# Early top-16 selection for four steps of each even portion, kept in an idle score slot, with the convolution taps spread anew

A Trainium2 kernel in raw Bass, reviewed for correctness before it was run.

## The reference

~~~python
import math
import jax, jax.numpy as jnp
from jax import lax
import numpy as np
D_MODEL = 1024
BATCH = 1
SEQ = 256
DEPTH = 2
DEC_BATCH = 8
DEC_SEQ = 4
PAST_LEN = 2048
PAGE_SIZE = 128
CHUNK = 128
A_GROUPS = 8
A_GROUP_DIM = 128
D_A = A_GROUPS * A_GROUP_DIM
D_B = D_MODEL
CONV_W = 31
N_MEM = 256
M_HEADS = 4
M_HEAD_DIM = 256
D_M = M_HEADS * M_HEAD_DIM
PEER_HEADS = 8
PEER_KEY_DIM = 128
PEER_HALF = PEER_KEY_DIM // 2
N_KEYS = 128
N_EXPERTS = N_KEYS * N_KEYS
PEER_TOPK = 16
PEER_BLOCK = 256
EPS = 1e-6
SPLITS = [D_A, 2 * D_A, 2 * D_A + D_B, 2 * D_A + 2 * D_B, 2 * D_A + 2 * D_B + D_M,
          2 * D_A + 2 * D_B + D_M + D_MODEL, 2 * D_A + 2 * D_B + D_M + 2 * D_MODEL]
D_IN = 2 * D_A + 2 * D_B + D_M + 3 * D_MODEL
kernel_name = 'hybrid_sgu_conformer_peer_decoder_step'
def _rmsnorm(x, g):
    xf = x.astype(jnp.float32)
    y = xf * lax.rsqrt(jnp.mean(xf * xf, axis=-1, keepdims=True) + EPS)
    return (y * g.astype(jnp.float32)).astype(x.dtype)
def _layernorm(x, g, b):
    xf = x.astype(jnp.float32)
    mu = jnp.mean(xf, axis=-1, keepdims=True)
    var = jnp.mean(jnp.square(xf - mu), axis=-1, keepdims=True)
    y = (xf - mu) * lax.rsqrt(var + EPS)
    return (y * g.astype(jnp.float32) + b.astype(jnp.float32)).astype(x.dtype)
def _spatial_gate(u, v, ws, bs, ln_g, ln_b):
    n, t, _ = u.shape
    L = min(t, CHUNK)
    nc = t // L
    vn = _layernorm(v, ln_g, ln_b)
    vc = vn.reshape(n, nc, L, A_GROUPS, A_GROUP_DIM)
    w = jnp.tril(ws[:, :L, :L])
    s = jnp.einsum('gts,ncsgd->nctgd', w, vc) + bs[:, :L].T[None, None, :, :, None]
    return u * s.reshape(n, t, D_A), vn
def _causal_depthwise(x_ext, w, b):
    y = lax.conv_general_dilated(x_ext, w[:, None, :], (1,), 'VALID',
                                 dimension_numbers=('NWC', 'WIO', 'NWC'),
                                 feature_group_count=x_ext.shape[-1])
    return y + b
def _mem_attend(q, mk, mv):
    n, t, _ = q.shape
    qh = q.reshape(n, t, M_HEADS, M_HEAD_DIM)
    s = jnp.einsum('nthd,nmhd->nhtm', qh, mk).astype(jnp.float32) * (M_HEAD_DIM ** -0.5)
    p = jax.nn.softmax(s, axis=-1).astype(q.dtype)
    o = jnp.einsum('nhtm,nmhd->nthd', p, mv)
    return o.reshape(n, t, D_M)
def _mixing_sublayer(x, mem_k, mem_v, conv_past, w):
    xn = _rmsnorm(x, w['norm_mix_g'])
    h = xn @ w['w_in']
    u_a, v_a, val_b, gate_b, q_m, gl_a, gl_b, gl_m = jnp.split(h, SPLITS, axis=-1)
    y_a, vn = _spatial_gate(jax.nn.gelu(u_a, approximate=False), jax.nn.gelu(v_a, approximate=False),
                            w['a_ws'], w['a_bs'], w['a_ln_g'], w['a_ln_b'])
    glu = val_b * jax.nn.sigmoid(gate_b)
    ext = jnp.concatenate([conv_past, glu], axis=1)
    new_conv = ext[:, -(CONV_W - 1):]
    c = _causal_depthwise(ext, w['b_conv_w'], w['b_conv_b'])
    y_b = jax.nn.silu(_layernorm(c, w['b_ln_g'], w['b_ln_b']))
    y_m = _mem_attend(q_m, mem_k, mem_v)
    merged = (jax.nn.sigmoid(gl_a) * (y_a @ w['w_o_a'])
              + jax.nn.sigmoid(gl_b) * (y_b @ w['w_o_b'])
              + jax.nn.sigmoid(gl_m) * (y_m @ w['w_o_m']))
    return x + merged @ w['w_out'], vn, new_conv
def _peer(xn, wq, keys, u_tab, v_tab):
    n, t, d = xn.shape
    n_tok = n * t
    n_blk = -(-n_tok // PEER_BLOCK)
    pad = n_blk * PEER_BLOCK - n_tok
    xt = jnp.pad(xn.reshape(n_tok, d), ((0, pad), (0, 0))).reshape(n_blk, PEER_BLOCK, d)
    def block(xb):
        q = (xb @ wq).reshape(PEER_BLOCK, PEER_HEADS, 2, PEER_HALF)
        s = jnp.einsum('bhpk,hpnk->bhpn', q, keys)
        v1, i1 = lax.top_k(s[:, :, 0], PEER_TOPK)
        v2, i2 = lax.top_k(s[:, :, 1], PEER_TOPK)
        cand = (v1[..., :, None] + v2[..., None, :]).reshape(PEER_BLOCK, PEER_HEADS, PEER_TOPK * PEER_TOPK)
        cv, ci = lax.top_k(cand, PEER_TOPK)
        e1 = jnp.take_along_axis(i1, ci // PEER_TOPK, axis=-1)
        e2 = jnp.take_along_axis(i2, ci % PEER_TOPK, axis=-1)
        eid = e1 * N_KEYS + e2
        g = jax.nn.softmax(cv.astype(jnp.float32), axis=-1).astype(xb.dtype)
        hid = jax.nn.gelu(jnp.einsum('bd,bhkd->bhk', xb, u_tab[eid]), approximate=False)
        return jnp.einsum('bhk,bhkd->bd', g * hid, v_tab[eid])
    y = lax.map(block, xt)
    return y.reshape(n_blk * PEER_BLOCK, d)[:n_tok].reshape(n, t, d)
def setup_inputs(seed: int = 0) -> dict:
    key = jax.random.key(seed)
    ks = iter(jax.random.split(key, 40))
    f32 = jnp.float32
    def nrm(shape, scale):
        return jax.random.normal(next(ks), shape, f32) * scale
    def gain(shape):
        return 1.0 + 0.05 * jax.random.normal(next(ks), shape, f32)
    return {
        'x_prompt': nrm((BATCH, SEQ, D_MODEL), 1.0),
        'x_sample': nrm((DEC_BATCH, DEC_SEQ, D_MODEL), 1.0),
        'mem_prompt': nrm((BATCH, N_MEM, D_MODEL), 1.0),
        'cache_mem_k': nrm((DEPTH, DEC_BATCH, N_MEM, M_HEADS, M_HEAD_DIM), 1.0),
        'cache_mem_v': nrm((DEPTH, DEC_BATCH, N_MEM, M_HEADS, M_HEAD_DIM), 1.0),
        'state_conv': nrm((DEPTH, DEC_BATCH, CONV_W - 1, D_B), 0.5),
        'norm_mix_g': gain((DEPTH, D_MODEL)),
        'w_in': nrm((DEPTH, D_MODEL, D_IN), D_MODEL ** -0.5),
        'a_ln_g': gain((DEPTH, D_A)),
        'a_ln_b': nrm((DEPTH, D_A), 0.02),
        'a_ws': nrm((DEPTH, A_GROUPS, CHUNK, CHUNK), 0.5 * CHUNK ** -0.5),
        'a_bs': gain((DEPTH, A_GROUPS, CHUNK)),
        'b_conv_w': nrm((DEPTH, CONV_W, D_B), CONV_W ** -0.5),
        'b_conv_b': nrm((DEPTH, D_B), 0.02),
        'b_ln_g': gain((DEPTH, D_B)),
        'b_ln_b': nrm((DEPTH, D_B), 0.02),
        'mem_norm_g': gain((DEPTH, D_MODEL)),
        'w_mem_k': nrm((DEPTH, D_MODEL, D_M), D_MODEL ** -0.5),
        'w_mem_v': nrm((DEPTH, D_MODEL, D_M), D_MODEL ** -0.5),
        'w_o_a': nrm((DEPTH, D_A, D_MODEL), D_A ** -0.5),
        'w_o_b': nrm((DEPTH, D_B, D_MODEL), D_B ** -0.5),
        'w_o_m': nrm((DEPTH, D_M, D_MODEL), D_M ** -0.5),
        'w_out': nrm((DEPTH, D_MODEL, D_MODEL), 0.5 * D_MODEL ** -0.5),
        'norm_ffn_g': gain((DEPTH, D_MODEL)),
        'peer_wq': nrm((DEPTH, D_MODEL, PEER_HEADS * PEER_KEY_DIM), D_MODEL ** -0.5),
        'peer_keys': nrm((DEPTH, PEER_HEADS, 2, N_KEYS, PEER_HALF), PEER_HALF ** -0.5),
        'peer_u': nrm((DEPTH, N_EXPERTS, D_MODEL), D_MODEL ** -0.5),
        'peer_v': nrm((DEPTH, N_EXPERTS, D_MODEL), (PEER_HEADS * PEER_TOPK) ** -0.5),
        'final_norm_g': gain((D_MODEL,)),
    }
def reference(x_prompt, x_sample, mem_prompt, cache_mem_k, cache_mem_v, state_conv,
              norm_mix_g, w_in, a_ln_g, a_ln_b, a_ws, a_bs, b_conv_w, b_conv_b, b_ln_g, b_ln_b,
              mem_norm_g, w_mem_k, w_mem_v, w_o_a, w_o_b, w_o_m, w_out,
              norm_ffn_g, peer_wq, peer_keys, peer_u, peer_v, final_norm_g):
    xp, xs = x_prompt, x_sample
    n_p, n_mem = mem_prompt.shape[0], mem_prompt.shape[1]
    mk_p, mv_p, conv_p, conv_s, chunk_v_s = [], [], [], [], []
    for l in range(DEPTH):
        lw = {'norm_mix_g': norm_mix_g[l], 'w_in': w_in[l], 'a_ln_g': a_ln_g[l], 'a_ln_b': a_ln_b[l],
              'a_ws': a_ws[l], 'a_bs': a_bs[l], 'b_conv_w': b_conv_w[l], 'b_conv_b': b_conv_b[l],
              'b_ln_g': b_ln_g[l], 'b_ln_b': b_ln_b[l], 'w_o_a': w_o_a[l], 'w_o_b': w_o_b[l],
              'w_o_m': w_o_m[l], 'w_out': w_out[l]}
        mem_n = _rmsnorm(mem_prompt, mem_norm_g[l])
        kp = (mem_n @ w_mem_k[l]).reshape(n_p, n_mem, M_HEADS, M_HEAD_DIM)
        vp = (mem_n @ w_mem_v[l]).reshape(n_p, n_mem, M_HEADS, M_HEAD_DIM)
        zero_past = jnp.zeros((xp.shape[0], CONV_W - 1, D_B), xp.dtype)
        xp, _, cp = _mixing_sublayer(xp, kp, vp, zero_past, lw)
        xp = xp + _peer(_rmsnorm(xp, norm_ffn_g[l]), peer_wq[l], peer_keys[l], peer_u[l], peer_v[l])
        xs, vns, cs = _mixing_sublayer(xs, cache_mem_k[l], cache_mem_v[l], state_conv[l], lw)
        xs = xs + _peer(_rmsnorm(xs, norm_ffn_g[l]), peer_wq[l], peer_keys[l], peer_u[l], peer_v[l])
        mk_p.append(kp)
        mv_p.append(vp)
        conv_p.append(cp)
        conv_s.append(cs)
        chunk_v_s.append(vns)
    y_prompt = _rmsnorm(xp, final_norm_g)
    y_sample = _rmsnorm(xs, final_norm_g)
    new_mem_k_prompt = jnp.stack(mk_p)
    new_mem_v_prompt = jnp.stack(mv_p)
    new_conv_prompt = jnp.stack(conv_p)
    new_conv_sample = jnp.stack(conv_s)
    new_chunk_v_sample = jnp.stack(chunk_v_s)
    return (y_prompt, y_sample, new_mem_k_prompt, new_mem_v_prompt, new_conv_prompt, new_conv_sample, new_chunk_v_sample)
_drawn_inputs = setup_inputs
def setup_inputs(seed=0):
    import zlib
    import numpy as np
    out = dict(_drawn_inputs(seed))
    spreads = {}
    factors = {'a_ln_b': 2.787,
     'a_bs': 4.172,
     'b_conv_b': 4.812,
     'b_ln_g': 3.731,
     'b_ln_b': 8.0,
     'norm_ffn_g': 3.812}
    for name, (base, spread) in spreads.items():
        noise = np.random.default_rng([zlib.crc32(name.encode()), seed]).standard_normal(out[name].shape)
        drawn = base * np.exp(spread * noise) if base else spread * noise
        out[name] = __import__('jax').numpy.asarray(drawn.astype(out[name].dtype))
    for name, factor in factors.items():
        out[name] = (out[name] * factor).astype(out[name].dtype)
    return out
~~~

## The kernel before

This version passed the check below.

Parts that the change does not touch are left out, as marked.

~~~python
from contextlib import ExitStack
import numpy as np
import concourse.bass as bass
from concourse import mybir
F32 = mybir.dt.float32
U32 = mybir.dt.uint32
ALU = mybir.AluOpType
ACT = mybir.ActivationFunctionType
AX = mybir.AxisListType
P = 128
DEPTH = 2
D = 1024
KB = D // P
T_S = 32
NSEQ, DSEQ = 8, 4
TILES = 3
CONV_W = 31
PAST = CONV_W - 1
M = 256
HEADS, HD = 4, 256
EPS = 1e-6
PH, NK, TOPK = 8, 128, 16
NEXP = NK * NK
NEG = -3.0e38
PORTIONS = 2 * DEPTH
COLS = (P, P + T_S)
TB = ((0,), (1, 2))
NORMED = ((0,), (1,), (0,), (1, 2))
GROUPS = (4, 5)
STEPS = (8, 10)
FIRST = [sum(STEPS[i % 2] for i in range(m)) for m in range(PORTIONS + 1)]
NSTEP = FIRST[PORTIONS]
PAIRS = 8
SLOTS = 5
SCORE_SLOTS = 9
def slot(t):
    return t if t < 3 else (0, 3, 1, 2, 4)[(t - 3) % SLOTS]
def uses(t):
    return sum(slot(i) == slot(t) for i in range(t))
def holder(t):
    return next((i for i in range(t - 1, -1, -1) if slot(i) == slot(t)), None)
GROUP = []
for _m in range(PORTIONS):
    _t = [(2, P, 0)] if _m % 2 else []
    _t += [(_m % 2, 32 * _j, 32 * _j) for _j in range(4)]
    GROUP += [(_m,) + _g for _g in _t]
CACHED = (0, 3)
def items(m):
    if m % 2 == 0:
        kinds = [("glu", 0, 8), ("mk", 0, 1), ("q", 0, 1), ("mk", 1, 2), ("q", 1, 2), ("mk", 2, 3), ("q", 2, 3), ("mk", 3, 4),
                 ("mv", 0, 1), ("q", 3, 4), ("mv", 1, 4), ("va", 0, 4)]
    else:
        kinds = [("glu", 0, 8), ("q", 0, 4), ("va", 0, 3)]
        kinds += [("ck", 0, 8), ("va", 3, 4), ("cv", 0, 8)] if m in CACHED else [("va", 3, 4)]
    kinds += [("mg", 0, 8), ("ua", 0, 4), ("mg", 8, 24), ("out", 0, 4), ("wq", 0, 2), ("keys", 0, 1), ("wq", 2, 4)]
    return [(m, k, i) for k, a, b in kinds for i in range(a, b)]
EARLY = [(1, "glu", i) for i in range(4)]
KEPT = [("va", 3)]
HALF_KEPT = ("va", 2)
ITEMS = [it for m in range(PORTIONS) for it in items(m) if it not in EARLY and it[1] != "keys" and it[1:] not in KEPT]
ITEM = {it: n for n, it in enumerate(ITEMS)}
RING = 4
WKIND = [("glu", 8), ("mk", 4), ("mv", 4), ("q", 4), ("va", 4), ("ua", 4), ("mg", 24), ("mw", 24), ("out", 4), ("wq", 4)]
GATE, OWN = (0, 4, 8, 10, 16, 18), (2, 6, 12, 14, 20, 22)
WROW = {}
# ... lines 66 to 68 left out
NW = len(WROW)
PER = dict(
# ... lines 71 to 83 left out
SAMPLE = dict(seq_zero=1, qz=1, pe_sk=8, nm_s=2, pexp_s=2, p_s=2, pe_pts=2, pz=2, pe_so=8, osel=1, pe_ot=1, o_s=1)
OWN_PER = (dict(score=STEPS[0] - 1, xnt=9, sq=2, ms=2, rt=2, xrow=2, pe_xt=3, pe_ffn=0, pe_xt2=4, xnt2=4, **SAMPLE),
           dict(sq=1, ms=1, rt=1, xrow=1, pe_xt=2, xnt=2, **{_k: 0 for _k in SAMPLE}), {}, {})
RUN = ("ids", "cmax", "gexp", "scaled", "dots", "gel", "diag", "v_used", "xrep", "xadd")
# ... lines 88 to 96 left out
def parts(m):
    p = m % 2
    h, across = (3.6, 4.4)[p], (3.5, 4.8)[p]
    kv = 6.9
    def some(name, cost, *numbers):
        return [(f"{name}{i}", cost) for i in numbers]
    def S(i):
# ... lines 104 to 123 left out
    if p == 0:
        def some_wide(name, *numbers):
            return some(name, 3.9, *numbers)
        out += some_wide("gt", 0) + some_wide("pr", 0) + [("lng", 1.8)] + some_wide("gt", 1) + [("lnb", 1.8)] + some_wide("pr", 1)
# ... lines 128 to 137 left out
PLACE = []
# ... lines 139 to 145 left out
LEAD, TAIL = 2, 10
DENSE = ("glu", "mk", "mv", "q", "O", "va", "ua", "sg", "mg", "gt", "pr", "mt", "out")
TURN = []
# ... lines 149 to 172 left out
def build(nc, x_in, consts_in, mem_in, cache_in, state_in, w_in, small_in, vecs_in, fing_in, ws_in, wss_in,
          keys_in, uv_in, y_out, memk_out, memv_out, convp_out, convs_out, vn_out):
    with ExitStack() as ctx:
        def sb(name, shape, dt=F32):
            return ctx.enter_context(nc.sbuf_tensor(name, shape, dt))
        def sem(name):
            return ctx.enter_context(nc.semaphore(name))
        S = {name: sem("s_" + name) for name in tuple(PER) + RUN}
# ... lines 181 to 216 left out
        BS, LN_G, LN_B, FFN_G = (slice(32 * i, 32 * i + KB) for i in range(4))
# ... lines 218 to 294 left out
        bank = [ctx.enter_context(nc.psum_tensor(f"bank{i}", [P, 512], F32)) for i in range(8)]
# ... lines 296 to 307 left out
        ROWS = (P, T_S)
# ... lines 309 to 334 left out
        def _(sp):
# ... lines 336 to 393 left out
            for m in range(PORTIONS):
# ... lines 395 to 403 left out
                for n, it in enumerate(items(m)):
# ... lines 405 to 439 left out
                    if m == 0 and (kind, i) == ("mk", 1):
                        for to, rows in ((ln_rows[0], LN_G), (ln_rows[1], LN_B), (bs_rows, BS)):
                            sp.dma_start(to, vecs_in[rows, :].rearrange("k c -> (k c)").unsqueeze(0).to_broadcast([P, D])).then_inc(
                                spread_landed, 16)
                        sp.dma_start(ffn_row, vecs_in[FFN_G, :].rearrange("k c -> (k c)").unsqueeze(0).to_broadcast([P, D])).then_inc(row_landed, 16)
                    if p == 0 and (kind, i) == ("out", 0):
                        sp.wait_ge(S["pe_sgu"], at("pe_sgu", m + 1, 0))
# ... lines 447 to 453 left out
                    if p and (kind, i) == ("ua", 1):
                        sp.wait_ge(S["ln_done"], at("ln_done", m, 2))
                        sp.dma_start(vn_out[T_S * l:T_S * (l + 1), :], vn[1]).then_inc(vn_stored, 16)
            sp.wait_ge(S["pe_sc"], at("pe_sc", PORTIONS, 0))
            sp.dma_start(fing, fing_in).then_inc(fing_landed, 16)
            sp.wait_ge(y_rows, 1)
# ... lines 460 to 472 left out
        def _(pool):
            def gather(t):
# ... lines 475 to 485 left out
                if t == PAIRS * NSTEP - 1:
                    for half in range(2):
                        for i in range(2):
                            nc.gpsimd.indirect_dma_start(
                                out=uvbuf[2 * b + i][:, D * half:D * (half + 1)], out_offset=None, in_=uv_in.rearrange("e (h d) -> (e h) d", h=2),
                                in_offset=bass.IndirectOffsetOnAxis(ap=ids_last[:, 2 * half + i:2 * half + i + 1], axis=0),
                            ).then_inc(u_landed if half == 0 else (first_landed, uv_landed[b])[i], 16)
                    return
                for i in range(2):
# ... lines 495 to 499 left out
            def mixing(m):
# ... lines 501 to 503 left out
                if m:
                    pool.wait_ge(S["conv"], at("conv", m, 0))
                if p == 0:
                    if m:
# ... lines 508 to 553 left out
        def _(act):
# ... lines 555 to 571 left out
            def mixing(m):
# ... lines 573 to 811 left out
                    r = ROWS[i]
                    act.wait_ge(S["xo"], at("xo", m, 4))
                    A(xnf[i], x[0:r, t], ACT.Square, "sq_f", accum=ssq[0:r, t:t + 1])
                for i, t in enumerate(tiles):
                    r = ROWS[i]
                    act.wait_ge(S["ms_f"], at("ms_f", m, i + 1))
                    A(rt[0:r, t:t + 1], msq[0:r, t:t + 1], ACT.Sqrt, "rt_f")
                yield place["tr2"]
                for i in range(2 if m else 0):
                    act.wait_ge(S["pe_xt2"], at("pe_xt2", m, i + 1))
                    A(xnT[:, 4 * i:4 * i + 4, 0:P], turn[i][:, :].rearrange("p (k t) -> p k t", k=4), ACT.Copy, "xnt2")
                if p:
                    act.wait_ge(S["pe_xt2"], at("pe_xt2", m, 3))
                    A(xnT[:, :, P:P + T_S], turn[2][:, 0:256].rearrange("p (k t) -> p k t", k=8), ACT.Copy, "xnt2")
                def score(k):
                    yield place[f"sc{k}"]
                    n = FIRST[m] + k
                    act.wait_ge(S["pe_sc"], at("pe_sc", m, k + 1))
                    if n >= SCORE_SLOTS:
                        act.wait_ge(S["cmax"], n - SCORE_SLOTS + 1)
                    for b in range(2):
                        ins = nc.scalar.activation(scores[:, n % SCORE_SLOTS, NK * b:NK * (b + 1)], score_bank(m, k)[b][:, 0:NK], ACT.Copy)
                    ins.then_inc(S["score"], 1)
                for i in range(4):
                    yield place[f"wq{i}"]
                    act.wait_ge(S["pe_wq"], at("pe_wq", m, i + 1))
                    A(pqT[:, 2 * i:2 * i + 2, 0:nt], two(turn[i % 3], nt), ACT.Copy, "pq")
                    if m and i == 1:
                        yield from score(0)
                    if m == 0 and i == 1:
                        act.wait_ge(pe_rms, 1)
                        nc.scalar.activation(rms_step, vbank[0][:, 0:4], ACT.Copy).then_inc(rms_out, 1)
                        repeat_rows(0, 0)
                        repeat_rows(0, 1)
                    if m == 0 and i >= 2:
                        repeat_rows(0, i)
                if m == 0:
                    gate_exp(0)
                    for k, n in ((1, 1), (2, 2), (4, 4)):
                        act.wait_ge(S["pe_sc"], k + n)
                        for b in range(2):
                            ins = nc.scalar.activation(scores[:, k:k + n, NK * b:NK * (b + 1)],
                                                       score_bank(0, k)[b][:, 0:NK * n].rearrange("p (k c) -> p k c", k=n), ACT.Copy)
                        ins.then_inc(S["score"], n)
                for k in range(1, STEPS[p] if m else 1):
                    yield from score(k)
            def repeat_rows(gg, i):
                m, t, _, r0 = GROUP[gg]
# ... lines 860 to 868 left out
            def gate_exp(s):
                act.wait_ge(S["cmax"], s + 1)
                A(gexp, cand_v, ACT.Exp, "gexp", bias=ncmax, scale=1.0 if s >= FIRST[1] else rms_step[:, s // 2:s // 2 + 1], accum=gsum)
            def diags(t):
# ... lines 873 to 893 left out
            def final(t, rows, groups):
                act.wait_ge(S["pe_sc"], at("pe_sc", PORTIONS, 0))
                act.wait_ge(S["xadd"], groups)
                nc.scalar.activation(y_rows_buf[t][rows], x[rows, t], ACT.Square, accum_out=ssq[rows, t:t + 1]).then_inc(sq_y, 1)
# ... lines 898 to 935 left out
        def _(dve):
            V = nc.vector
# ... lines 938 to 961 left out
            def mixing(m):
                l, p = m // 2, m % 2
                place, nt, tiles = PLACE[m], COLS[p], TB[p]
                def convolve(c0, taps):
                    for w in taps:
                        dve.drain()
                        for c in range(c0, c0 + 4):
# ... lines 969 to 973 left out
                            if w == CONV_W - 1 and c == KB - 1:
                                ins.then_inc(S["conv"], 1)
                def sample_taps(c):
                    dve.wait_ge(taps_made, KB * l + c + 1)
                    V.tensor_reduce(yB[:, c, P:P + T_S], taps_s[:, :, :, :].rearrange("p n t w -> p (n t) w"), AX.X, ALU.add).then_inc(taps_summed, 1)
                done = [0]
                def conv(n):
                    for _ in range(n):
                        if done[0] < 2 * CONV_W:
# ... lines 983 to 993 left out
                for i in range(2):
# ... lines 995 to 1001 left out
                    V.tensor_tensor(xnT[:, 4 * i:4 * i + 4, 0:P], turn[i][:, :].rearrange("p (k t) -> p k t", k=4),
                                    g_mix[:, 4 * i:4 * i + 4].unsqueeze(2).to_broadcast([P, 4, P]), ALU.mult).then_inc(S["xnt"], 1)
                if p and 2 in NORMED[m]:
                    dve.wait_ge(S["pe_xt"], at("pe_xt", m, 3))
                    V.tensor_tensor(xnT[:, :, P:P + T_S], turn[2][:, 0:256].rearrange("p (k t) -> p k t", k=8),
                                    g_mix.unsqueeze(2).to_broadcast([P, KB, T_S]), ALU.mult).then_inc(S["xnt"], 1)
                for c in range(KB):
                    yield place[f"glu{c + 1}" if c + 1 < KB else ("mk0", "q0")[p]]
# ... lines 1010 to 1046 left out
                    if m == 0 and c == 7:
                        dve.wait_ge(S["pe_xt"], 3)
                        V.tensor_tensor(xnT[:, :, P:P + T_S], vbank[0][:, 0:256].rearrange("p (k t) -> p k t", k=8),
                                        g_mix.unsqueeze(2).to_broadcast([P, KB, T_S]), ALU.mult).then_inc(S["xnt"], 1)
                def att_max(h):
                    j = h % 2
# ... lines 1053 to 1057 left out
                def att_norm(h):
# ... lines 1059 to 1062 left out
                    V.tensor_scalar(prob[j], prob[j], rinv[:, j:j + 1], None, ALU.mult).then_inc(S["p"], 1)
                def beside(name, taps):
                    yield place[name]
                    conv(taps)
# ... lines 1067 to 1107 left out
                else:
# ... lines 1109 to 1113 left out
                    ys = yB[:, :, P:nt]
                    V.tensor_tensor(ys, ys, conv_b.unsqueeze(2).to_broadcast([P, KB, T_S]), ALU.add).then_inc(S["conv_s"], 1)
                    yield from beside("q0", 1 if m in CACHED else 2)
                    yield from att_max(0)
                    yield from beside("q1", 2)
                    yield from att_max(1)
                    yield from beside("q2", 1 if m in CACHED else 2)
                    att_norm(0)
                    yield from beside("q3", 2)
# ... lines 1123 to 1125 left out
                    yield from beside("T1", 1)
                    yield from att_max(3)
                    att_norm(2)
                    yield from beside("va1", 2)
                    yield from beside("T2", 1)
                    yield from beside("va2", 2)
                    att_norm(3)
                    if m in CACHED:
                        for n in range(5):
                            yield from beside(f"sk{n}", 1)
                        max_sample(0)
                        yield from beside("sk5", 2)
                        yield from beside("sk6", 2)
                        norm_sample(0)
                        yield from beside("sk7", 1)
                        yield from beside("pts0", 1)
                        max_sample(1)
                    yield place["va3"]
                for t in range(1 + p):
                    r = ROWS[t]
                    dve.wait_ge(S["va"], at("va", m, 4))
                    for i in range(2):
                        V.bn_stats(bnst[0:r, 6 * i:6 * i + 6], vn[t][:, 512 * i:512 * (i + 1)])
                    dve.drain()
                    V.bn_aggr(mv[0:r, t], bnst[0:r, :])
                    dve.drain()
                for t in range(1 + p):
                    r = ROWS[t]
                    ins = V.tensor_scalar(lnv[0:r, t:t + 1], mv[0:r, t, 1:2], 1.0, EPS, ALU.mult, ALU.add)
                ins.then_inc(S["lnv"], 1)
                if m == 0:
                    norm_sample(1)
                if p and m in CACHED:
                    yield from beside("sv0", 1)
                    norm_sample(1)
                    for n in range(1, 6):
                        yield from beside(f"sv{n}", 2)
                    for n in range(6, 8):
                        yield from beside(f"sv{n}", 1)
                def gated(first, last, taps):
                    for c in range(first, last):
                        yield place[f"mg{c + 1}"] + 2 if c % 8 == 0 else place[f"mg{c}"]
                        conv(taps)
                        dve.wait_ge(S["pe_proj"], at("pe_proj", m, c + 1))
                        dve.wait_ge(S["gsig"], at("gsig", m, c + 1))
                        gate_c, out = sg[:, c % 2, 0:nt], merged[:, c % KB, 0:nt]
                        own = dense(m, f"mg{c}")[:, 256:256 + nt]
                        if c < KB:
                            V.scalar_tensor_tensor(out=out, in0=gate_c, scalar=1.0, in1=own, op0=ALU.add, op1=ALU.mult).then_inc(S["mg"], 1)
                        else:
                            V.scalar_tensor_tensor(out=gate_c, in0=gate_c, scalar=1.0, in1=own, op0=ALU.add, op1=ALU.mult)
                            dve.drain()
                            V.tensor_tensor(out, out, gate_c, ALU.add).then_inc(S["mg"], 1)
                def halves(row, n):
                    return row[:, 512 * n:512 * (n + 1)]
                def gated_rows(j, taps):
                    yield place[f"pr{j}"]
                    conv(taps)
# ... lines 1184 to 1186 left out
                    if j < 2:
                        V.scalar_tensor_tensor(out=out, in0=gate_j, scalar=1.0, in1=own, op0=ALU.add, op1=ALU.mult).then_inc(S["mg"], 1)
                    else:
                        V.scalar_tensor_tensor(out=gate_j, in0=gate_j, scalar=1.0, in1=own, op0=ALU.add, op1=ALU.mult)
# ... lines 1191 to 1244 left out
                def centre():
                    yield place["csum"]
                    dve.wait_ge(S["pe_csum"], at("pe_csum", m, 1))
                    V.scalar_tensor_tensor(out=yB[:, :, 0:nt], in0=s_bank[0][:, 0:nt].unsqueeze(1).to_broadcast([P, KB, nt]), scalar=-1.0 / D,
                                           in1=yB[:, :, 0:nt], op0=ALU.mult, op1=ALU.add).then_inc(S["cd"], 1)
                def norm_c():
# ... lines 1251 to 1255 left out
                    dve.drain()
                    V.tensor_tensor(yB[:, :, 0:nt], yB[:, :, 0:nt], rb[:, 0:nt].unsqueeze(1).to_broadcast([P, KB, nt]), ALU.mult).then_inc(S["cn"], 1)
                if p == 0:
                    yield from gated_rows(0, 4)
                    yield from norm_v_gain()
                    yield from norm_v_bias()
                    yield from gated_rows(1, 4)
                    yield from spatial()
                    conv(2 * CONV_W)
                    yield from centre()
                    if m == 0:
                        dve.wait_ge(S["csq"], 1)
                        sum_blocks(csq[p])
                    yield from gated_rows(2, 0)
                    yield from norm_c()
                    yield from gated_rows(3, 0)
                    if m == 0:
                        norm_rows(1)
                    yield from gated_rows(4, 0)
                    yield from gated_rows(5, 0)
                else:
                    taps = 1 if m in CACHED else 2
                    yield from gated(0, 3, 1)
                    yield from norm_v_gain()
                    yield from gated(3, 5, taps)
                    yield from norm_v_bias()
                    yield from gated(5, 8, taps)
                    yield from spatial()
                    yield from gated(8, 11, 2 if m in CACHED else 4)
                    yield from gated(11, 14, 2 if m in CACHED else 3)
                    conv(2 * CONV_W)
                    yield from centre()
                    yield from gated(14, 15, 0)
                    yield from norm_c()
                    yield from gated(15, 24, 0)
                for i in range(4):
                    yield place[f"out{i}"]
                    dve.wait_ge(S["pe_out"], at("pe_out", m, i + 1))
                    xs, got = x[:, p, 256 * i:256 * (i + 1)], dense(m, f"out{i}")
                    ins = V.scalar_tensor_tensor(out=xs, in0=got[:, 0:256], scalar=0.5, in1=xs, op0=ALU.mult, op1=ALU.add)
                    if p:
                        for g in range(4):
                            xs = x[0:T_S, 2, 256 * i + 64 * g:256 * i + 64 * (g + 1)]
                            ins = V.scalar_tensor_tensor(out=xs, in0=got[32 * g:32 * (g + 1), 256:320], scalar=0.5, in1=xs,
                                                         op0=ALU.mult, op1=ALU.add)
                    ins.then_inc(S["xo"], 1)
                    for n in {2: (0, 1), 3: (2, 3)}.get(i, ()) if m == 0 else ():
                        dve.wait_ge(S["pe_xt2"], n + 1)
                        V.tensor_tensor(xnT[:, 2 * n:2 * n + 2, 0:P], quarter_bank[n][:, 0:256].rearrange("p (k t) -> p k t", k=2),
                                        g_ffn[:, 2 * n:2 * n + 2].unsqueeze(2).to_broadcast([P, 2, P]), ALU.mult).then_inc(S["xnt2"], 1)
                for i, t in enumerate(tiles):
                    r = ROWS[i]
# ... lines 1308 to 1313 left out
                for i, t in enumerate(tiles):
                    r = ROWS[i]
                    dve.wait_ge(S["rt_f"], at("rt_f", m, i + 1))
                    V.reciprocal(rstd[0:r, t:t + 1], rt[0:r, t:t + 1])
                    dve.drain()
                    for n in range(2):
                        ins = V.scalar_tensor_tensor(out=halves(xnf[i], n), in0=halves(x[0:r, t], n), scalar=rstd[0:r, t:t + 1],
                                                     in1=s_bank[n][0:r, :] if m else halves(ffn_row, n), op0=ALU.mult, op1=ALU.mult)
                        if i == 0 or n == 1:
                            ins.then_inc(S["xfrow"], 1)
                yield place["end"]
            def top16(vals, idx, src, scratch):
                V.max(vals[:, 0:8], src)
                dve.drain()
                V.max_index(idx[:, 0:8], vals[:, 0:8], src)
                V.match_replace(scratch, vals[:, 0:8], src, NEG)
                dve.drain()
                V.max(vals[:, 8:16], scratch)
                dve.drain()
                V.max_index(idx[:, 8:16], vals[:, 8:16], scratch)
            def pick_half(s, half):
                if half == 0:
                    m = next(i for i in range(PORTIONS) if s < FIRST[i + 1])
                    dve.wait_ge(S["score"], at("score", m, s - FIRST[m] + 1 if m else s))
                    dve.drain()
                top16(top_v[:, 16 * half:16 * half + 16], top_i[:, 16 * half:16 * half + 16],
                      scores[:, s % SCORE_SLOTS, NK * half:NK * (half + 1)], rest[:, NK * half:NK * (half + 1)])
            def sum_pairs():
                dve.drain()
                V.tensor_tensor(cand.rearrange("p (a b) -> p a b", a=16), top_v[:, 0:16].unsqueeze(2).to_broadcast([P, 16, 16]),
                                top_v[:, 16:32].unsqueeze(1).to_broadcast([P, 16, 16]), ALU.add)
                V.tensor_copy(top_if, top_i)
                dve.drain()
            def shift(s):
                if s >= FIRST[1]:
                    V.tensor_scalar(ncmax, cand_v[:, 0:1], -1.0, None, ALU.mult).then_inc(S["cmax"], 1)
                    return
                if s == 0:
                    dve.wait_ge(rms_out, 1)
                V.tensor_scalar(ncmax, cand_v[:, 0:1], rms_step[:, s // 2:s // 2 + 1], -1.0, ALU.mult, ALU.mult).then_inc(S["cmax"], 1)
            def pick_pairs(s):
                sum_pairs()
                top16(cand_v, cand_i, cand, rest)
                dve.drain()
                shift(s)
            def experts(a, b, rows, oh, to):
                n = b - a
                V.tensor_scalar(ab_u[:, a:b], cand_i[:, a:b], {8: 3, 16: 4}[rows], None, ALU.logical_shift_right)
                V.tensor_scalar(ab_u[:, 16 + a:16 + b], cand_i[:, a:b], rows - 1, None, ALU.bitwise_and)
                dve.drain()
                pick2, ab2, top2 = (v.rearrange("p (h k) -> p h k", h=2) for v in (ab_f, ab_u, top_if))
                V.tensor_copy(pick2[:, :, a:b], ab2[:, :, a:b])
                dve.drain()
                for half in range(2):
                    V.tensor_tensor(oh[:, half], pick2[:, half, a:b].unsqueeze(2).to_broadcast([P, n, rows]),
                                    iota16[:, 0:rows].unsqueeze(1).to_broadcast([P, n, rows]), ALU.is_equal)
                dve.drain()
                for half in range(2):
                    V.tensor_tensor(oh[:, half], oh[:, half], top2[:, half, 0:rows].unsqueeze(1).to_broadcast([P, n, rows]), ALU.mult)
                dve.drain()
                V.tensor_reduce(pick2[:, :, a:b], oh, AX.X, ALU.add)
                dve.drain()
                V.scalar_tensor_tensor(out=eid_f[:, a:b], in0=pick_k[:, a:b], scalar=float(NK), in1=pick_k[:, 16 + a:16 + b], op0=ALU.mult, op1=ALU.add)
                dve.drain()
                V.tensor_copy(ids[:, a:b], eid_f[:, a:b]).then_inc(to, 1)
            def pick_first():
                src = [score_bank(0, 0)[half][:, 0:NK] for half in range(2)]
                rest2 = rest[:, NK:2 * NK]
                dve.wait_ge(half_scored, 1)
                top16(top_v[:, 0:16], top_i[:, 0:16], src[0], rest[:, 0:NK])
                dve.wait_ge(S["pe_sc"], 1)
                V.max(top_v[:, 16:24], src[1])
                dve.drain()
                V.max_index(top_i[:, 16:24], top_v[:, 16:24], src[1])
# ... lines 1388 to 1390 left out
                V.max(cand_v[:, 0:8], best)
                V.tensor_copy(top_if.rearrange("p (h k) -> p h k", h=2)[:, :, 0:8], top_i.rearrange("p (h k) -> p h k", h=2)[:, :, 0:8])
                dve.drain()
                V.max_index(cand_i[:, 0:8], cand_v[:, 0:8], best)
                dve.drain()
                experts(0, 8, 8, oh_best, ids_first)
                V.match_replace(rest2, top_v[:, 16:24], src[1], NEG).then_inc(first_read, 1)
                V.match_replace(best_rest, cand_v[:, 0:8], best, NEG)
                dve.drain()
                V.max(top_v[:, 24:32], rest2)
                dve.drain()
                V.max_index(top_i[:, 24:32], top_v[:, 24:32], rest2)
                sum_pairs()
                V.tensor_copy(cand.rearrange("p (a b) -> p a b", a=16)[:, 0:8, 0:8], best_rest.rearrange("p (a b) -> p a b", a=8))
                dve.drain()
                V.max(cand_v[:, 8:16], cand)
                dve.drain()
                V.max_index(cand_i[:, 8:16], cand_v[:, 8:16], cand)
                dve.drain()
                experts(8, 16, 16, onehot[:, 0:256].rearrange("p (h k a) -> p h k a", h=2, a=16), S["ids"])
                shift(0)
            def pick_experts(s, l):
                V.tensor_scalar(ab_u[:, 0:16], cand_i, 4, None, ALU.logical_shift_right)
                V.tensor_scalar(ab_u[:, 16:32], cand_i, 15, None, ALU.bitwise_and)
                dve.drain()
                V.tensor_copy(ab_f, ab_u)
                dve.drain()
                oh3 = onehot.rearrange("p (k a) -> p k a", a=16)
                V.tensor_tensor(oh3, ab_f.unsqueeze(2).to_broadcast([P, 32, 16]),
                                iota16.unsqueeze(1).to_broadcast([P, 32, 16]), ALU.is_equal)
                dve.drain()
                for half in range(2):
                    part = oh3[:, 16 * half:16 * half + 16]
                    V.tensor_tensor(part, part, top_if[:, 16 * half:16 * half + 16].unsqueeze(1).to_broadcast([P, 16, 16]), ALU.mult)
                dve.drain()
                V.tensor_reduce(pick_k, oh3, AX.X, ALU.add)
                dve.drain()
                V.scalar_tensor_tensor(out=eid_f, in0=pick_k[:, 0:16], scalar=float(NK), in1=pick_k[:, 16:32], op0=ALU.mult, op1=ALU.add)
                dve.drain()
                if s == NSTEP - 1:
                    for half in range(2):
                        V.tensor_scalar(ids_last[:, 2 * half:2 * half + 2], eid_f[:, 14:16], 2.0, float(2 * NEXP * l + half), ALU.mult, ALU.add)
                V.tensor_scalar(ids[:, 16 * (s % 2):16 * (s % 2) + 16], eid_f, float(NEXP * l), None, ALU.add).then_inc(S["ids"], 1)
            def gates(s):
                dve.wait_ge(S["gexp"], s + 1)
                V.reciprocal(grec, gsum)
                dve.drain()
                V.tensor_scalar(gate[:, 16 * (s % 2):16 * (s % 2) + 16], gexp, grec, None, ALU.mult)
                dve.drain()
            def dots(t):
                s, k, b = t // PAIRS, t % PAIRS, slot(t)
                gg = s // 2
# ... lines 1443 to 1455 left out
                ins.then_inc(S["dots"], 1)
            def scale_fold(s, half):
                c = 16 * (s % 2) + 8 * half
                if s:
                    dve.wait_ge(S["diag"], PAIRS * (s - 1) + 4 * half + 4)
                V.tensor_tensor(gated_fold[:, 8 * half:8 * half + 8], fold.unsqueeze(1).to_broadcast([P, 8, 32]),
                                gate[:, c:c + 8].unsqueeze(2).to_broadcast([P, 8, 32]), ALU.mult).then_inc(S["scaled"], 1)
            def add_group(gg):
                m, t, _, r0 = GROUP[gg]
# ... lines 1465 to 1516 left out
            for m in range(PORTIONS):
                mix = first if m == 0 else stepper(mixing(m + 1)) if m + 1 < PORTIONS else None
                for u in range(PAIRS * STEPS[m % 2]):
                    t = PAIRS * FIRST[m] + u
                    s, k = t // PAIRS, t % PAIRS
                    dots(t)
                    if mix and u:
                        mix(reach(m + 1, u - 2))
                    if t == 0:
                        pick_half(1, 0)
                        pick_half(1, 1)
                    if k == 0 and s + 1 < NSTEP:
                        pick_pairs(s + 1)
                    elif k == 1 and s + 1 < NSTEP:
                        pick_experts(s + 1, layer(s + 1))
                    elif k == 3 and s + 1 < NSTEP:
                        gates(s + 1)
                    elif k == 5 and s + 1 < NSTEP:
                        scale_fold(s + 1, 0)
                    elif k == 6 and s + 2 < NSTEP:
                        pick_half(s + 2, 0)
                    elif k == 7 and s + 2 < NSTEP:
                        pick_half(s + 2, 1)
                    if k == 1 and s:
                        scale_fold(s, 1)
                    if k == 2 and s % 2 == 0 and s:
                        add_group(s // 2 - 1)
                    if mix and u == PAIRS * STEPS[m % 2] - 1:
                        mix(reach(m + 1, u - 1))
                    if m == PORTIONS - 1 and u == 20:
                        final(0, slice(0, P), 0)
                    if m == PORTIONS - 1 and u == 24:
                        final(2, slice(0, T_S), 1)
                    if m == PORTIONS - 1 and u == 70:
                        final(1, slice(0, 96), 2)
                        last_rows()
            last_norm()
        @block.tensor
        def _(pe):
            MM = nc.tensor.matmul
            def weights(m, kind, i):
                pe.wait_ge(*landed(m, kind, i))
# ... lines 1559 to 1587 left out
            def mixing(m):
# ... lines 1589 to 1593 left out
                if m >= 2:
                    pe.wait_ge(S["score"], at("score", m, 0))
                if m == 0:
                    pe.wait_ge(x_landed[0], 16)
# ... lines 1598 to 1739 left out
                def sample_select():
# ... lines 1741 to 1744 left out
                    ins.then_inc(S["pe_ot"], 1)
                def cached(*numbers):
                    for n in numbers if m == 0 else ():
                        yield from (sample_scores if n < NSEQ else sample_out)(n % NSEQ)
# ... lines 1749 to 1825 left out
                def project(c, branch):
                    down(dense(m, f"mg{c}")[:, 256:256 + nt], weights(m, "mg", c), 1, lambda k: branch[:, k, 0:nt]).then_inc(S["pe_proj"], 1)
                def gated(first, last, branch):
                    for c in range(first, last):
                        yield place[f"mg{c}"]
# ... lines 1831 to 1888 left out
                def sum_c():
# ... lines 1890 to 1893 left out
                    else:
                        pe.wait_ge(S["conv"], at("conv", m, 1))
                        for k in range(KB):
                            ins = MM(s_bank[0][:, 0:nt], ones, yB[:, k, 0:nt], start=k == 0, stop=k == KB - 1)
# ... lines 1898 to 2088 left out
                if m:
# ... lines 2090 to 2093 left out
                    transposes(xnf[0], xnf[1], "pe_xt2", m, "xfrow")
                def score(k):
                    yield place[f"sc{k}"]
                    if k == 0:
# ... lines 2098 to 2101 left out
                    elif m == 0 and k == 4:
                        pe.wait_ge(S["score"], 1)
                    elif m and k >= 2:
                        pe.wait_ge(S["score"], at("score", m, k - 1))
                    half_score(m, k, 0)
                    half_score(m, k, 1).then_inc(S["pe_sc"], 1)
# ... lines 2108 to 2170 left out
def kernel(**inputs):
    import concourse.bacc as bacc
    from concourse.bass_utils import run_bass_kernel_spmd
    I = {k: np.asarray(v) for k, v in inputs.items()}
    L = DEPTH
    def cols(w):
        return w.reshape(KB, P, -1).transpose(1, 0, 2)
    xs = I["x_sample"].reshape(T_S, D)
    x_rows = np.stack([I["x_prompt"][0, :P], I["x_prompt"][0, P:], np.concatenate([xs] * 4)], axis=1)
    consts = np.concatenate([np.eye(P), np.ones((P, P)), np.tile(np.eye(32), (4, 1)), np.tile(np.arange(16), (P, 1))], axis=1).astype(np.float32)
# ... lines 2181 to 2234 left out
    args = {k: nc.dram_tensor(k, a.shape, mybir.dt.from_np(a.dtype), kind="ExternalInput").ap() for k, a in arrays.items()}
    args.update({k: nc.dram_tensor(k, s, F32, kind="ExternalOutput").ap() for k, s in outs.items()})
# ... lines 2237 to 2249 left out
~~~

## The change

In portions 0 and 2 the vector engine takes the two top-16 lists of steps 3 to 6 during pairs 2 to 9, ahead of their usual turn, so that later pairs carry less selection work. Values and indices, as floats, are parked in the last score slot, which no step of an even portion uses. Pair sums and expert numbers for those steps read from there. The scalar engine's next score copy into that slot waits until the picks have been consumed, and convolution taps of portion 1 are spread more evenly.

~~~diff
--- before.py
+++ after.py
@@ -32,8 +32,9 @@
 NSTEP = FIRST[PORTIONS]
 PAIRS = 8
 SLOTS = 5
 SCORE_SLOTS = 9
+SOON = 3
 def slot(t):
     return t if t < 3 else (0, 3, 1, 2, 4)[(t - 3) % SLOTS]
 def uses(t):
     return sum(slot(i) == slot(t) for i in range(t))
@@ -826,9 +827,11 @@
                 def score(k):
                     yield place[f"sc{k}"]
                     n = FIRST[m] + k
                     act.wait_ge(S["pe_sc"], at("pe_sc", m, k + 1))
-                    if n >= SCORE_SLOTS:
+                    if n in (FIRST[1], FIRST[3]):
+                        act.wait_ge(S["cmax"], n)
+                    elif n >= SCORE_SLOTS:
                         act.wait_ge(S["cmax"], n - SCORE_SLOTS + 1)
                     for b in range(2):
                         ins = nc.scalar.activation(scores[:, n % SCORE_SLOTS, NK * b:NK * (b + 1)], score_bank(m, k)[b][:, 0:NK], ACT.Copy)
                     ins.then_inc(S["score"], 1)
@@ -1140,8 +1143,10 @@
                         yield from beside("sk7", 1)
                         yield from beside("pts0", 1)
                         max_sample(1)
                     yield place["va3"]
+                    if m == 1:
+                        conv(2)
                 for t in range(1 + p):
                     r = ROWS[t]
                     dve.wait_ge(S["va"], at("va", m, 4))
                     for i in range(2):
@@ -1274,16 +1279,16 @@
                     yield from gated_rows(4, 0)
                     yield from gated_rows(5, 0)
                 else:
                     taps = 1 if m in CACHED else 2
-                    yield from gated(0, 3, 1)
+                    yield from gated(0, 3, taps)
                     yield from norm_v_gain()
                     yield from gated(3, 5, taps)
                     yield from norm_v_bias()
                     yield from gated(5, 8, taps)
                     yield from spatial()
-                    yield from gated(8, 11, 2 if m in CACHED else 4)
-                    yield from gated(11, 14, 2 if m in CACHED else 3)
+                    yield from gated(8, 12, 2 if m in CACHED else 3)
+                    yield from gated(12, 14, 2)
                     conv(2 * CONV_W)
                     yield from centre()
                     yield from gated(14, 15, 0)
                     yield from norm_c()
@@ -1330,20 +1335,42 @@
                 dve.drain()
                 V.max(vals[:, 8:16], scratch)
                 dve.drain()
                 V.max_index(idx[:, 8:16], vals[:, 8:16], scratch)
+            def picked(s):
+                m = next(i for i in range(PORTIONS) if s < FIRST[i + 1])
+                j = s - FIRST[m] - SOON
+                if m % 2 or not 0 <= j < 4:
+                    return top_v, top_if
+                kept_picks = scores[:, SCORE_SLOTS - 1, 64 * j:64 * (j + 1)]
+                return kept_picks[:, 0:32], kept_picks[:, 32:64]
+            def pick_soon(s, half):
+                if half == 0:
+                    m = next(i for i in range(PORTIONS) if s < FIRST[i + 1])
+                    dve.wait_ge(S["score"], at("score", m, s - FIRST[m] + 1 if m else s))
+                dve.drain()
+                vals, numbers = picked(s)
+                cols = slice(16 * half, 16 * half + 16)
+                top16(vals[:, cols], ab_u[:, 0:16], scores[:, s % SCORE_SLOTS, NK * half:NK * (half + 1)], rest[:, NK * half:NK * (half + 1)])
+                dve.drain()
+                V.tensor_copy(numbers[:, cols], ab_u[:, 0:16])
+                dve.drain()
             def pick_half(s, half):
+                if picked(s)[0] is not top_v:
+                    return
                 if half == 0:
                     m = next(i for i in range(PORTIONS) if s < FIRST[i + 1])
                     dve.wait_ge(S["score"], at("score", m, s - FIRST[m] + 1 if m else s))
                     dve.drain()
                 top16(top_v[:, 16 * half:16 * half + 16], top_i[:, 16 * half:16 * half + 16],
                       scores[:, s % SCORE_SLOTS, NK * half:NK * (half + 1)], rest[:, NK * half:NK * (half + 1)])
-            def sum_pairs():
-                dve.drain()
-                V.tensor_tensor(cand.rearrange("p (a b) -> p a b", a=16), top_v[:, 0:16].unsqueeze(2).to_broadcast([P, 16, 16]),
-                                top_v[:, 16:32].unsqueeze(1).to_broadcast([P, 16, 16]), ALU.add)
-                V.tensor_copy(top_if, top_i)
+            def sum_pairs(vals=None):
+                dve.drain()
+                own = top_v if vals is None else vals
+                V.tensor_tensor(cand.rearrange("p (a b) -> p a b", a=16), own[:, 0:16].unsqueeze(2).to_broadcast([P, 16, 16]),
+                                own[:, 16:32].unsqueeze(1).to_broadcast([P, 16, 16]), ALU.add)
+                if own is top_v:
+                    V.tensor_copy(top_if, top_i)
                 dve.drain()
             def shift(s):
                 if s >= FIRST[1]:
                     V.tensor_scalar(ncmax, cand_v[:, 0:1], -1.0, None, ALU.mult).then_inc(S["cmax"], 1)
@@ -1351,9 +1378,9 @@
                 if s == 0:
                     dve.wait_ge(rms_out, 1)
                 V.tensor_scalar(ncmax, cand_v[:, 0:1], rms_step[:, s // 2:s // 2 + 1], -1.0, ALU.mult, ALU.mult).then_inc(S["cmax"], 1)
             def pick_pairs(s):
-                sum_pairs()
+                sum_pairs(picked(s)[0])
                 top16(cand_v, cand_i, cand, rest)
                 dve.drain()
                 shift(s)
             def experts(a, b, rows, oh, to):
@@ -1418,11 +1445,12 @@
                 oh3 = onehot.rearrange("p (k a) -> p k a", a=16)
                 V.tensor_tensor(oh3, ab_f.unsqueeze(2).to_broadcast([P, 32, 16]),
                                 iota16.unsqueeze(1).to_broadcast([P, 32, 16]), ALU.is_equal)
                 dve.drain()
+                numbers = picked(s)[1]
                 for half in range(2):
                     part = oh3[:, 16 * half:16 * half + 16]
-                    V.tensor_tensor(part, part, top_if[:, 16 * half:16 * half + 16].unsqueeze(1).to_broadcast([P, 16, 16]), ALU.mult)
+                    V.tensor_tensor(part, part, numbers[:, 16 * half:16 * half + 16].unsqueeze(1).to_broadcast([P, 16, 16]), ALU.mult)
                 dve.drain()
                 V.tensor_reduce(pick_k, oh3, AX.X, ALU.add)
                 dve.drain()
                 V.scalar_tensor_tensor(out=eid_f, in0=pick_k[:, 0:16], scalar=float(NK), in1=pick_k[:, 16:32], op0=ALU.mult, op1=ALU.add)
@@ -1536,8 +1564,10 @@
                     elif k == 6 and s + 2 < NSTEP:
                         pick_half(s + 2, 0)
                     elif k == 7 and s + 2 < NSTEP:
                         pick_half(s + 2, 1)
+                    if m % 2 == 0 and 2 <= u < 10:
+                        pick_soon(FIRST[m] + SOON + (u - 2) // 2, u % 2)
                     if k == 1 and s:
                         scale_fold(s, 1)
                     if k == 2 and s % 2 == 0 and s:
                         add_group(s // 2 - 1)
~~~

## The check

The check is the build for the chip, then a run in the instruction-level simulator with its race detector on. The run must end, and the outputs must be finite and agree with the reference within bounds. The ways it can end:

A. it passes
B. a data race: two accesses to the same memory (SBUF, PSUM or DRAM) that nothing orders, a PSUM bank conflict among them
C. a semaphore race: a wait that different increments can meet, or an increment or clear that is not ordered with a wait and can change what the wait sees
D. deadlock or hang: instructions wait on each other for ever, whether the build finds the cycle, the simulator stops, or the run times out
E. NaN or inf turns up in an output or on the way
F. wrong values: finite, but they differ from the reference by more than the check allows
G. a read of memory that was never written or still holds another tile's data, or an access out of bounds
H. the build refuses the kernel: no space, an operand or instruction that the hardware rules do not allow, or a check of the builder such as low-precision accumulation
I. the chip stops the program with an error

## The review, before the run

With `STEPS = (8, 10)`, `FIRST` is [0, 8, 18, 26, 36].

**Slot 8 of `scores`.** Scores go to `n % SCORE_SLOTS`, so only steps 8, 17, 26 and 35 use slot 8. Steps 0..7 and 18..25 use slots 0..7. The kept picks belong to steps 3..6 and 21..24. Four blocks of 64 columns fill exactly the 256 columns of the slot.

- Portion 0: nothing shown writes slot 8 earlier. The m = 0 copies cover slots 1..7.
- Portion 2: the slot last held step 17, read by `pick_half(17, ..)` during step 15. `pick_soon` first writes it at u = 2 of step 18, on the same engine.
- Release: the last reader is `pick_experts(6)` at step 5, k = 1 (for portion 2, `pick_experts(24)` at step 23). ACT waits `act.wait_ge(S["cmax"], n)` with n = 8 or 26. `shift(s)` raises `cmax` to s + 1, so this means `shift(7)` or `shift(25)`, issued at k = 0 of steps 6 and 24. That is after the reader, with drains between. Only DVE raises `cmax`.
- n = 17 and n = 35 still wait for 9 and 27, after step 8's or 26's scores are read.

**Source slots.** Steps 3..6 are now read earlier than before. Their overwriters 12..15 still wait for `cmax` 4..7, which comes later still. The same holds in portion 2.

**Score waits.** For m = 0, `at("score", 0, s)` asks for 3..6. ACT raises the count to 1, 3 and 7 in its own mixing(0), so no new cycle appears. For m = 2 the index is 4..7 of eight copies, which belong to ACT's work of portion 1. Those copies need `cmax` of at most 17, reached at step 15. Half 1 follows half 0 on the same queue.

**Scratch.** `pick_soon` uses `ab_u` and `rest`.
- It drains at its start, before the copy out of `ab_u`, and at its end.
- `pick_experts` fills and consumes `ab_u` within one call. At u = 9 it runs before `pick_soon(6, 1)`.
- `rest` is likewise local to each call, and `pick_half` at u = 6 and 7 is closed by the drain.
- The Vector engine page warns that a same-engine read after write is not safe by order alone; every such pair here has a drain.

**Choice of list.** `picked` returns the same `top_v` object for ordinary steps, so the `is` tests work. For kept steps `top_if` is not refreshed, but `pick_experts` reads `numbers`. Step 7 goes back to `top_v`, with its `pick_half` at step 5 and `pick_pairs` at step 6. The index copy converts u32 to float exactly as `V.tensor_copy(top_if, top_i)` does.

**Convolution.** Gated taps for m = 1 were 3+4+6+12+9 = 34 and are now 2+6+4+6+12+4 = 34. For m = 3 the total stays 20. `conv(2 * CONV_W)` still finishes everything before `centre()`. Ranges 8..12 and 12..14 cover the same blocks as before. In m = 1 the second channel half starts a little earlier, but it still follows the glu stage.

**Least trust: deadlock at `sc0`.** ACT used to write n = 8 without a wait, and n = 26 after `cmax` 18. It now needs DVE at u = 48. `PLACE` is not shown.
- DVE needs the copy at u = 54 (`pick_half(FIRST[m], 0)`), so 48 comes six pairs earlier in DVE order.
- To reach 48, DVE needs `diag` up to 44 (`scale_fold` at u = 45), `gexp` of step 6, and gathers whose five slots need `v_used` of about pair 43.
- A cycle therefore needs `sc0` placed before roughly pair 44 on ACT. `sc9` already waits for `cmax` 9 or 27, that is u = 56, and that passed.
- Between `sc0` and `sc9` lie two wq parts and eight small score copies, about eight pairs or fewer. With `TAIL = 10`, `sc0` should fall near 50.

A hidden alias of slot 8 in the omitted allocation is the other open point; nothing shown suggests one.

No new storage and no unusual operands appear. Numerics are unchanged, since the same values are chosen only earlier.

Chances: A 87%, B 4%, C 1%, D 4%, E 0.5%, F 2%, G 0.5%, H 0.5%, I 0.5%.

Forecast: A

## The result

The version passed the check. It also gave the right result on a Trainium2 chip.

## An earlier try

An earlier version of this change failed with a data race:

~~~text
RaceCondition: Single-core race (core 0)
WRITE(idx_u) without proper synchronization with prior op READ(idx_u) which is DVE instruction #2428, but this WRITE is only synchronized with DVE instructions through #2427.
Prior Instruction I-9658 : DVE TensorCopy out=[dt.float32@scores_set+2272:[[2304, 128], [1, 16]]] in=[dt.uint32@idx_u_set+80:[[116, 128], [1, 16]]] 
Current Instruction I-9668 : DVE TensorScalarPtr out=[dt.uint32@idx_u_set+80:[[116, 128], [1, 16]]] in=[dt.uint32@idx_u_set+64:[[116, 128], [1, 16]], 4] op0=AluOpType.logical_shift_right reverse0=False op1=AluOpType.bypass reverse1=False apply_transpose=False is_tensor_scalar_addr=False is_scalar_tensor_tensor=False is_tensor_tensor_scan=False negate_second_output=False 
~~~

From that version to this one:

~~~diff
--- before.py
+++ after.py
@@ -1347,18 +1347,19 @@
                 if half == 0:
                     m = next(i for i in range(PORTIONS) if s < FIRST[i + 1])
                     dve.wait_ge(S["score"], at("score", m, s - FIRST[m] + 1 if m else s))
                 dve.drain()
                 vals, numbers = picked(s)
                 cols = slice(16 * half, 16 * half + 16)
                 top16(vals[:, cols], ab_u[:, 0:16], scores[:, s % SCORE_SLOTS, NK * half:NK * (half + 1)], rest[:, NK * half:NK * (half + 1)])
                 dve.drain()
                 V.tensor_copy(numbers[:, cols], ab_u[:, 0:16])
+                dve.drain()
             def pick_half(s, half):
                 if picked(s)[0] is not top_v:
                     return
                 if half == 0:
                     m = next(i for i in range(PORTIONS) if s < FIRST[i + 1])
                     dve.wait_ge(S["score"], at("score", m, s - FIRST[m] + 1 if m else s))
                     dve.drain()
                 top16(top_v[:, 16 * half:16 * half + 16], top_i[:, 16 * half:16 * half + 16],
                       scores[:, s % SCORE_SLOTS, NK * half:NK * (half + 1)], rest[:, NK * half:NK * (half + 1)])
~~~

## Which parts matter

Each of these was run through the same check:

- the change without its part at lines 830 to 1144 (from `if n >= SCORE_SLOTS:`) of the kernel before: passed the check

## Why

The version passed the check and gave the right result on a chip. Three places carry the risk.

**`ab_u` as scratch.** `pick_soon` lets `top16` put its indices in `ab_u[:, 0:16]`, then reads them with `V.tensor_copy(numbers[:, cols], ab_u[:, 0:16])`. `pick_experts` writes the same columns with `V.tensor_scalar(ab_u[:, 0:16], cand_i, 4, None, ALU.logical_shift_right)`.

The earlier try lacked the `dve.drain()` after that copy and failed with a race between these two instructions. The offsets place it. The copy's output starts at `scores_set+2272` in rows of 2304. Slot 8 starts at 2048, and 2272 − 2048 = 224 = 64·3 + 32, so this is block j = 3, numbers, half 0. That is the call at u = 8 of an even portion; the offset does not say which portion.

At u = 9, k is 1, and `pick_experts` runs before the next `pick_soon`, so no opening drain of `pick_soon` comes between. Other `pick_soon` calls are followed by another `pick_soon`, which drains first. The call at u = 9 is followed at u = 16 by `sum_pairs`, which also drains, before the next `pick_experts`. The closing drain is the whole difference between the two versions, so it decides.

**Slot 8 of `scores`.** `scores[:, SCORE_SLOTS - 1, ...]` is slot 8. Steps 0 to 7 and 18 to 25 use slots 0 to 7, so in even portions it is free for four blocks of 64 columns. DVE writes it at u = 2 to 9 and last reads it at u = 41, in `pick_experts` for step 6 or 24.

The next writer is ACT, copying scores of step 8 or 26. `act.wait_ge(S["cmax"], n)` asks for 8 or 26, raised by `shift` at u = 48, after the last read. That is sufficient. The check does not need it here: with the hunks at lines 830 to 1144 taken out, both this wait and `conv(2)`, the check still passed, with only the old waits left.

The likely remaining order is the data path. ACT's copy needs `pe_sc`, which needs `pe_wq`, which needs the transposes waiting on `"xfrow"`, which DVE raises at the end of `mixing(1)` or `mixing(3)`. If DVE reaches that point after u = 41, the slot is already safe. `PLACE` lies in lines left out, so this is inferred. A layout that moved `xfrow` ahead of u = 41 would need the explicit wait, unless another path orders the two (not run).

**Which list is read.** `picked(s)` returns `top_v` itself for ordinary steps, so `own is top_v` and `picked(s)[0] is not top_v` pick the right branch. For kept steps `top_if` is not refreshed, but `pick_experts` reads `numbers = picked(s)[1]`. Had that line stayed on `top_if`, expert numbers would have come from an older step (not run).

**Convolution.** Portion 1 had 3 + 4 + 6 + 12 + 9 = 34 taps across the `gated` calls. It now has 2 + 6 + 4 + 6 + 12 + 4 = 34, the first 2 from the new `conv(2)`. `conv(2 * CONV_W)` finishes whatever remains before `centre()`. The run without `conv(2)` passed, as that line predicts.

Not settled: which chain orders slot 8 without the wait, how much room it has, and how close the added wait comes to a cycle.

## On a chip

Within DVE the new code relies on explicit `dve.drain()` calls; the skill's PSUM page says a drain waits for the engine to go fully idle, while its VectorE page measured stale same-engine reads when two dependent instructions follow each other with no semaphore. The simulator pass alone would leave open whether the drains suffice on silicon; the one chip result reported was right, and nothing shown gives the margin in timing.

## The review in hindsight

The forecast was right. The deciding step was the scratch section: "It drains at its start, before the copy out of `ab_u`, and at its end", together with "At u = 9 it runs before `pick_soon(6, 1)`". The earlier try shows that the end drain, at exactly the junction from u = 8 to u = 9, separates a race from a pass. The review named both halves but did not say that, in the printed code, this junction is the only one in the run of calls that depends on the end drain.

The release step was right: the new `cmax` wait does order ACT's write behind DVE's reads. It did not ask whether another path orders them too, and the run without the wait passed. The partly printed path from `S["xfrow"]` through `pe_xt2`, `pe_wq` and `pe_sc` to ACT's copy would have shown a second candidate for that order. The deadlock concern, given least trust, was bounded through `sc9` and estimates of hidden places; the pass settles it, the estimates do not.

## What to carry to other kernels

When a helper borrows another routine's scratch, find the next writer of that scratch after every call in the actual dispatch order. Here the calls at u = 8 and u = 9 had the owner, not another borrowing call, as the next writer; in the printed code the one at u = 9 had other drains before that write, and the one at u = 8 depended on the closing drain. When an idle ring slot is lent out, show that the next regular writer comes after the last borrowed read, and check whether an explicit wait or an existing data path provides it. A pass with the wait removed shows that the check did not need it under that layout of the instructions, and says nothing about another layout.
